# A change to a kernel

A Trainium2 kernel in raw Bass. Each change is traced through the code before it is run; then its result is given, and at the end why.

## The inputs

From the reference program:

~~~python
D_MODEL = 2048
BATCH = 1
SEQ = 256
DEPTH = 1
SB_HEADS = 4
SB_HEAD_DIM = 256
SB_WIDTH = SB_HEADS * SB_HEAD_DIM
Q_BLOCK = 128
K_BLOCK = 128
GM_GROUPS = 4
GM_CHUNK = 128
GM_WIDTH = 512
GM_GROUP_DIM = GM_WIDTH // GM_GROUPS
S5_WIDTH = 512
S5_GROUP_DIM = 16
S5_GROUPS = S5_WIDTH // S5_GROUP_DIM
S5_STATE = 64
S5_DT_MIN = 1e-3
S5_DT_MAX = 1e-1
N_BRANCH = 3
MEM_LEN = 256
X_HEADS = 4
X_HEAD_DIM = 128
X_WIDTH = X_HEADS * X_HEAD_DIM
FFN_HIDDEN = ((8 * D_MODEL + 3 * 256 - 1) // (3 * 256)) * 256
RMS_EPS = 1e-6
OFF_Q = SB_WIDTH
OFF_K = OFF_Q + SB_WIDTH
OFF_V = OFF_K + SB_WIDTH
OFF_GM = OFF_V + 2 * GM_WIDTH
OFF_S5 = OFF_GM + S5_WIDTH
N_IN = OFF_S5 + N_BRANCH * D_MODEL
kernel_name = "hybrid_sb_gmlp_s5_gated_block"
~~~

The reference program's inputs, by name, type and shape:

~~~text
x: float32 [1, 256, 2048]
mem: float32 [1, 256, 2048]
mix_pre_gain: float32 [1, 2048]
mix_post_gain: float32 [1, 2048]
w_in: float32 [1, 2048, 10752]
gm_v_gain: float32 [1, 512]
gm_w_s: float32 [1, 4, 128, 128]
gm_b_s: float32 [1, 4, 128]
s5_lam_re: float32 [1, 32, 64]
s5_lam_im: float32 [1, 32, 64]
s5_log_dt: float32 [1, 32]
s5_b_re: float32 [1, 32, 64, 16]
s5_b_im: float32 [1, 32, 64, 16]
s5_c_re: float32 [1, 32, 16, 64]
s5_c_im: float32 [1, 32, 16, 64]
s5_d: float32 [1, 512]
s5_w_glu: float32 [1, 512, 1024]
w_br_a: float32 [1, 1024, 2048]
w_br_b: float32 [1, 512, 2048]
w_br_c: float32 [1, 512, 2048]
w_out: float32 [1, 2048, 2048]
xattn_pre_gain: float32 [1, 2048]
xattn_post_gain: float32 [1, 2048]
mem_gain: float32 [1, 2048]
w_xq: float32 [1, 2048, 512]
w_xkv: float32 [1, 2048, 1024]
w_xo: float32 [1, 512, 2048]
ffn_pre_gain: float32 [1, 2048]
ffn_post_gain: float32 [1, 2048]
w_ffn_in: float32 [1, 2048, 11264]
w_ffn_out: float32 [1, 5632, 2048]
~~~

## The kernel

This version passes the check below. Parts that the changes do not touch are left out, as marked.

~~~python
from contextlib import ExitStack
import math
import concourse.bass as bass
from concourse import mybir
F32 = mybir.dt.float32
F32R = mybir.dt.float32r
BF16 = mybir.dt.bfloat16
ACT = mybir.ActivationFunctionType
ALU = mybir.AluOpType
AX = mybir.AxisListType
P = 128
HALVES = 2
SEQ = P * HALVES
D = 2048
NC = 512
KT = D // P
UK = 2
RING = 4
CU = KT // UK
# ... lines 20 to 24 left out
FFN = 5632
OFF_GATES = 3072 + 1024 + 512
OFF_S5 = 3072 + 1024
EPS = 1e-6
U_S5, U_PRE, U_PROJ, U_MID, U_GLU, U_GATE = 0, 8, 32, 96, 104, 108
U_BR, U_OUT, U_MK, U_XQ, U_MV = 172, 204, 236, 244, 252
U_XO, U_FI, U_FO, U_END = 260, 268, 444, 532
# ... lines 32 to 45 stand in the diff
TWO_PI = 2 * math.pi
PI_A = 6.28125
PI_B = 0.0019350051879882812
PI_C = TWO_PI - PI_A - PI_B
ROUND = 1.5 * 2 ** 23
PI_MAX = 3.1415925
class Chain:
    def __init__(self, engine, sem):
        self.engine, self.sem, self.count, self.offset = engine, sem, 0, 0
    def enter(self, reg, first, per):
        self.entered, self.per = self.count, per
        self.offset = (reg - first) * per if first else reg * per
    def leave(self, n):
        assert self.count - self.entered == self.per, (self.count - self.entered, self.per)
        self.count, self.offset = self.entered + n * self.per, 0
    def link(self, instruction):
        instruction.then_inc(self.sem, 1)
        self.count += 1
        self.engine.wait_ge(self.sem, self.offset + self.count)
def trunk(nc, units, x, x_t, mem, mem_t, columns, gm_ws_t, s5_b_t, s5_c_t, gm_v_gain,
          mix_post_gain, xattn_post_gain, ffn_post_gain, out):
    with ExitStack() as ctx:
        base = (nc.sbuf_base + 31) // 32 * 32
        KB = 1024
        def at(name, kb, shape, dt=F32):
            return nc.alloc_sbuf_tensor_at(name, [P] + shape, dt, offset=base + int(kb * KB))
        def ps(name, shape):
            return ctx.enter_context(nc.psum_tensor(name, shape, F32))
        def sem(name):
            return ctx.enter_context(nc.semaphore(name))
        raw = at("raw", 0, [RING, UK, NC])
        w_hi = at("w_hi", 16, [RING, UK, NC], F32R)
        w_lo = at("w_lo", 32, [RING, UK, NC], F32R)
        xT_hi = at("xT_hi", 48, [KT, SEQ], F32R)
        xT_lo = at("xT_lo", 64, [KT, SEQ], F32R)
# ... lines 81 to 156 left out
        hT_hi = at("hT_hi", 80, [FFN // P, SEQ], F32R)
        hT_lo = at("hT_lo", 124, [FFN // P, SEQ], F32R)
        silu_g = at("silu_g", 168, [HALVES, NC])
        hb = at("hb", 172, [HALVES, NC])
        hT_st = at("hT_st", 176, [HALVES, 4, 4, 32])
        h_blk = at("h_blk", 196, [HALVES, 4, 4, 32])
        xg = at("xg", 140, [HALVES, 4, 4, P])
# ... lines 164 to 169 stand in the diff
        ident = at("ident", 204.5, [P])
        lt = at("lt", 205, [P])
        gt = at("gt", 205.5, [P])
        le = at("le", 206, [P])
        ones = at("ones", 206.5, [P])
        cols = at("cols", 207, [P])
        ss = at("ss", 207.5, [4, HALVES, 4])
        inv = at("inv", 207.625, [8, HALVES])
# ... lines 178 to 181 left out
        acc = ps("acc", [P, HALVES, NC])
        side = ps("side", [P, 4, NC])
        tr = ps("tr", [P, 2, NC])
        def bank(b, h):
            return acc[:, h] if b == 0 else tr[:, h] if b == 3 else side[:, 2 * (b - 1) + h]
        w_landed = [sem(f"w_landed{i}") for i in range(RING)]
        hi_ready, lo_ready, unit_used = sem("hi_ready"), sem("lo_ready"), sem("unit_used")
        acc0_full = sem("acc0_full")
        acc_taken = [sem("acc0_taken"), sem("acc1_taken")]
        turned, turn_hi, turn_lo = sem("turned"), sem("turn_hi"), sem("turn_lo")
        inv_ready, rstd_ready = sem("inv_ready"), sem("rstd_ready")
# ... lines 193 to 218 left out
        mg_ready, xres_landed, gain_landed, mq_landed, m_raw_landed, mq_squared = (
            sem("mg_ready"), sem("xres_landed"), sem("gain_landed"), sem("mq_landed"), sem("m_raw_landed"),
            sem("mq_squared"))
        h_blocked = sem("h_blocked")
# ... lines 223 to 228 stand in the diff
        squared, x1_ready, x2_ready = sem("squared"), sem("x1_ready"), sem("x2_ready")
        k_turned, kx_ready, q_turned, qx_ready = sem("k_turned"), sem("kx_ready"), sem("q_turned"), sem("qx_ready")
        xz_done, xmax_ready, xexp_done, xp_ready, p_turned, pT_ready, xo_done, xo_hi, xo_lo = (
            sem("xz_done"), sem("xmax_ready"), sem("xexp_done"), sem("xp_ready"), sem("p_turned"),
            sem("pT_ready"), sem("xo_done"), sem("xo_hi"), sem("xo_lo"))
        y3_part, y3_std, out_ready, out_landed = sem("y3_part"), sem("y3_std"), sem("out_ready"), sem("out_landed")
        block = ctx.enter_context(nc.Block())
# ... lines 236 to 238 left out
        @block.sync
        def _(sp_):
            def load(u, slot):
                if not isinstance(u, int) or u >= RING:
                    sp_.wait_ge(lo_ready, u - (RING - 1))
                src = units[u] if isinstance(u, int) else units[bass.ds(u, 1)].rearrange("o p n -> (o p) n")
                sp_.dma_start(raw[:, slot].rearrange("p a b -> p (a b)"), src).then_inc(w_landed[slot], 16)
# ... lines 246 to 250 left out
            sp_.dma_start(x_raw[:, 1], x_t[0][:, SEQ:]).then_inc(xT_landed[0], 16)
            sp_.dma_start(raw[:, 0, 1], units[0][:, NC:]).then_inc(w_landed[0], 16)
            sp_.dma_start(x_raw[:, 2], x_t[1][:, 0:SEQ]).then_inc(xa_landed[1], 16)
            sp_.dma_start(raw[:, 1, 0], units[1][:, 0:NC]).then_inc(wa_landed[1], 16)
            sp_.dma_start(x_raw[:, 3], x_t[1][:, SEQ:]).then_inc(xT_landed[1], 16)
            sp_.dma_start(raw[:, 1, 1], units[1][:, NC:]).then_inc(w_landed[1], 16)
            for j in range(2, RING):
                load_x_turned(j)
                load(j, j)
            for j in range(RING, CU):
                load_x_turned(j)
                load(j, j % RING)
# ... lines 263 to 282 stand in the diff
            sp_.wait_ge(out_landed, 16 * len(OUT_PARTS))
        @block.gpsimd
        def _(pool):
# ... lines 286 to 368 left out
            g.dma_start(post_gain3[:], ffn_post_gain[0:1].to_broadcast([P, D])).then_inc(gain_landed, 16)
        @block.scalar
        def _(act):
# ... lines 372 to 375 left out
            def split(ub, qb, j):
                u = ub + j
                if isinstance(u, int) and u >= U_END:
                    return
                act.wait_ge(w_landed[j % RING], (qb + j // RING + 1) * 16)
# ... lines 381 to 412 stand in the diff
                else:
                    act.wait_ge(unit_used, u_last + 1)
            def take(g, u_last, dst, func, norm=None, b=0):
                for h in range(HALVES):
                    wait_acc(h, g, u_last)
                    src = bank(b, h)
                    d = dst(h)
                    if len(d.shape) == 3:
                        src = src.rearrange("p (b c) -> p b c", c=P)
                    a_.activation(d, src, func, scale=r_of(norm, h) if norm is not None else 1.0).then_inc(acc_taken[h], 1)
            def square(g, u_last, n, col, before, b=0):
                for h in range(HALVES):
                    wait_acc(h, g, u_last)
                    a_.activation(junk[:], bank(b, h), ACT.Square,
                                  accum_out=ss[:, n % 4, h, bass.ds(col, 1)]).then_inc(squared, 1)
                    act.wait_ge(squared, before + (h + 1))
# ... lines 429 to 444 left out
            def hidden_hi(i):
                act.wait_ge(hT_turned, i * 256)
                ks = bass.ds(i * 4 - 4, 4)
                a_.activation(hT_hi[:, ks].rearrange("p k (g c) -> p k g c", c=32),
                              hT_st[:].rearrange("p h b k c -> p k (h b) c"), ACT.Copy).then_inc(hT_hi_ready, 1)
# ... lines 450 to 708 left out
            act.wait_ge(rstd_ready, 6)
            def gate_half(i):
                for h in range(HALVES):
                    wait_acc(h, i * 2 + G_FI, i * 16 + (U_FI + 7))
                    a_.activation(silu_g[:, h], acc[:, h], ACT.Silu, scale=r_of(N_X2, h)).then_inc(acc_taken[h], 1)
            gate_half(0)
            for j in range(8, 16):
                if j == 9:
                    act.wait_ge(s_ready, 1)
                    a_.activation(S_hi[:].rearrange("p m q t -> p (m q t)"), S_f[:].rearrange("p m q t -> p (m q t)"),
                                  ACT.Copy).then_inc(s_hi, 1)
# ... lines 720 to 757 stand in the diff
        def _(dve):
            own = Chain(dve, dve_own)
            v_ = nc.vector
            def split(ub, j):
                u = ub + j
                if isinstance(u, int) and u >= U_END:
                    return
                s = j % RING
                dve.wait_ge(hi_ready, u + 1)
                v_.tensor_tensor(w_lo[:, s], raw[:, s], w_hi[:, s].bitcast(F32), ALU.subtract).then_inc(lo_ready, 1)
            def split_at(slot, v, hi=w_hi, lo=w_lo):
                dve.wait_ge(hi_ready, v + 1)
# ... lines 770 to 806 stand in the diff
                else:
                    dve.wait_ge(unit_used, u_last + 1)
            def turn_lo_parts(t, dst_hi, dst_lo, k0, gain=None, k0_gain=None):
                for b in range(2):
                    dve.wait_ge(turn_hi, t + b + 1)
                    if gain is None:
                        ks = bass.ds(k0 + 2 * b, 2)
                        last = v_.tensor_tensor(dst_lo[:, ks].rearrange("p k t -> p (k t)"), tr[:, b],
                                                dst_hi[:, ks].rearrange("p k t -> p (k t)").bitcast(F32), ALU.subtract)
                    else:
                        for k in range(2):
                            ks = bass.ds(k0 + (2 * b + k), 1)
                            last = v_.scalar_tensor_tensor(
# ... lines 820 to 823 left out
            def hidden_turn(i):
                if i == 1:
                    for h in range(HALVES):
                        dve.wait_ge(acc_taken[h], i * 2 + G_FI)
                else:
                    dve.wait_ge(hb_ready, i - 1)
                for h in range(HALVES):
                    last = v_.transpose(h_blk[:, h].rearrange("p a k c -> p k a c"),
                                        hb[:, h].rearrange("p (k a c) -> p k a c", k=4, a=4))
                last.then_inc(h_blocked, 1)
            def hidden_lo(i):
                dve.wait_ge(hT_hi_ready, i)
                ks = bass.ds(i * 4 - 4, 4)
                v_.tensor_tensor(hT_lo[:, ks].rearrange("p k (g c) -> p k g c", c=32),
                                 hT_st[:].rearrange("p h b k c -> p k (h b) c"),
                                 hT_hi[:, ks].rearrange("p k (g c) -> p k g c", c=32).bitcast(F32),
                                 ALU.subtract).then_inc(hT_ready, 1)
# ... lines 841 to 847 left out
            def gained(sq, dst, gain, col, b=0, norm=None):
                for h in range(HALVES):
                    dve.wait_ge(squared, sq + h)
                    if norm is not None and h == 1:
                        inverse(norm, D, 0)
                    v_.tensor_tensor(dst[:, h, bass.ds(col, NC)], bank(b, h), gain[:, bass.ds(col, NC)],
                                     ALU.mult).then_inc(acc_taken[h], 1)
# ... lines 855 to 1193 left out
            MX, NB, SUM, INV = range(4)
# ... lines 1195 to 1302 left out
            def x_sums_lo():
                dve.wait_ge(s_hi, 1)
                v_.tensor_tensor(S_lo[:].rearrange("p m q t -> p (m q t)"), S_f[:].rearrange("p m q t -> p (m q t)"),
                                 S_hi[:].rearrange("p m q t -> p (m q t)").bitcast(F32), ALU.subtract).then_inc(s_lo, 1)
            def product_first(h):
                wait_acc(h, G_FI + 1, U_FI + 15)
                dve.wait_ge(acc_taken[h], G_FI + 1)
                v_.scalar_tensor_tensor(hb[:, h], bank(1, h), rstd[:, N_X2, h:h + 1], silu_g[:, h],
                                        ALU.mult, ALU.mult).then_inc(acc_taken[h], 1)
            for j in range(8, 16):
                if j == 8:
# ... lines 1314 to 1332 stand in the diff
                for h in range(HALVES):
                    dve.wait_ge(acc_taken[h], i * 2 + (G_FI + 2))
# ... lines 1335 to 1400 stand in the diff
                    if half == h:
                        v_.scalar_tensor_tensor(xres[:, h, c0:c1], yg3[:, h, c0:c1], rstd[:, N_Y3, h:h + 1],
                                                xres[:, h, c0:c1], ALU.mult, ALU.add).then_inc(out_ready, 1)
        @block.tensor
        def _(pe):
            def chunk(ub, j0, g, units, hi, lo, side_step=None, first=True, last=True, k0=0, b=0, lag=1):
                for j in range(units):
                    s = (j0 + j) % RING
                    pe.wait_ge(lo_ready, ub + (j0 + j + 1))
                    for h in range(HALVES):
                        if first and j == 0 and lag:
                            pe.wait_ge(acc_taken[h], g + (1 - lag))
                        tok = slice(h * P, (h + 1) * P)
                        for k in range(UK):
                            kt = k0 + UK * j + k
                            begin, end = first and j == 0 and k == 0, last and j == units - 1 and k == UK - 1
# ... lines 1417 to 1636 left out
            for h in range(HALVES):
                pe.wait_ge(acc_taken[h], G_FI)
                for j in range(CU):
# ... lines 1640 to 1644 left out
                    mm = half_unit(0, h, xT_hi, xT_lo, UK * j, whi[:, j % RING], wlo[:, j % RING], j == 0, j == CU - 1)
                    if h == 1:
                        mm.then_inc(unit_used, 1)
                    elif j == CU - 1:
                        mm.then_inc(acc0_full, 1)
# ... lines 1650 to 1653 left out
            chunk(U_FI, CU, G_FI + 1, CU, xT_hi, xT_lo, b=1, lag=2)
            def pair_product(v, dst, hi, lo, begin, end):
                pe.wait_ge(lo_ready, v + 1)
                whi, wlo = w_hi[:, v % RING], w_lo[:, v % RING]
                for q in range(2):
                    pe.matmul(dst, hi(q), whi[:, q], start=(begin and q == 0), stop=False)
# ... lines 1660 to 1725 stand in the diff
    import concourse.bacc as _bacc
    from concourse import mybir as _mybir
    from concourse.bass_utils import run_bass_kernel_spmd as _run
    x = {name: _np.asarray(a) for name, a in inputs.items()}
    def column_chunk(w, col, k0=0, k1=None):
        part = w[0, k0 * P:None if k1 is None else k1 * P, col:col + NC]
        return part.reshape(-1, UK, P, NC).transpose(0, 2, 1, 3).reshape(-1, P, UK * NC)
    w_in = x["w_in"]
    gate = [column_chunk(w_in, OFF_GATES + c * NC) for c in range(12)]
    order = [column_chunk(w_in, OFF_S5), gate[8], gate[9], gate[10]]
    order += [column_chunk(w_in, c * NC) for c in range(8)]
    order += [gate[11]] + [column_chunk(x["s5_w_glu"], c * NC) for c in range(2)] + gate[:8]
    for i in range(4):
        order += [column_chunk(x[name], i * NC) for name in ("w_br_a", "w_br_b", "w_br_c")]
# ... lines 1740 to 1754 stand in the diff
        return a.reshape(-1, P).T
    def pair_column(a):
        return a.reshape(S5_PAIRS, 2 * STATE).T
# ... lines 1758 to 1764 left out
    for r, (b_part, c_part) in enumerate((("s5_b_re", "s5_c_re"), ("s5_b_im", "s5_c_im"))):
# ... lines 1766 to 1778 left out
    for name, a in laid.items():
        a = _np.ascontiguousarray(a)
        arrays[f"in_{name}"] = a
        args.append(nc.dram_tensor(f"in_{name}", a.shape, _mybir.dt.from_np(a.dtype), kind="ExternalInput").ap())
    args.append(nc.dram_tensor("out_0", (1, SEQ, D), F32, kind="ExternalOutput").ap())
# ... lines 1784 to 1786 left out
~~~

## The check

Each version is built for the chip and then run in the instruction-level simulator with its race detector on. The run must end, and the outputs must be finite and agree with the reference within bounds. A version can fail by a data race, a semaphore race, a deadlock, NaN or inf, wrong values, a read of memory that it has not written, or a refusal by the build. The simulator fills memory that was never written with NaN and refuses most reads of bytes that still belong to an earlier tile. The race detector takes semaphore waits and drains, with what follows from them, as order. Queue order serves between TensorE's matmuls and transposes, except in the row-tile case below; on another engine it does not order a compute instruction's write after an earlier compute instruction's read, whatever the distance. It also counts as data races, when nothing orders them, two engines on one PSUM bank and 32-partition quadrant, reads included; two matmuls from different row tiles of one tiling mode into one bank and quadrant; and two Pool instructions in which different Q7 cores both read or both write the same 16 partitions, the cores being counted from each operand's start partition. A wait on an engine's compute instruction covers its earlier compute instructions. Most reads of SBUF or PSUM bytes last written under another tensor's name are refused, padding included.

## Change 1, to the kernel above

~~~diff
--- before.py
+++ after.py
@@ -32,14 +32,51 @@
 G_S5, G_PRE, G_PROJ, G_MID, G_GLU, G_GATE, G_BR, G_OUT, G_MK, G_XQ, G_MV, G_XO, G_FI, G_FO = (
     0, 1, 4, 12, 13, 15, 23, 35, 39, 40, 41, 42, 46, 68)
 T_GLU, T_BR, T_X1 = 0, 2, 10
-FI_LOADS, FI_SPLITS, W_SPLITS = 16, 19, 7
-S_FI, S_FO, S_END = 284, 474, 562
-def pair_base(i):
+FI_SPLITS, FO_SPLITS, PAIRED = 19, 53, 3
+S_FI, S_FO, S_END = 284, 474, 580
+def late_units():
+    loads, steps = [], {}
+    free, rounds = [S_FI - 3 + k for k in range(RING)], [S_FI // RING] * RING
+    slot, pairs = 0, 0
+    def load():
+        nonlocal slot
+        s, slot = slot, (slot + 1) % RING
+        rounds[s] += 1
+        loads.append((S_FI + len(loads), s, free[s]))
+        return s, rounds[s] * 16
+    def plain(count):
+        for _ in range(count):
+            s, landed = load()
+            v = S_FI + len(steps)
+            steps[v] = ("plain", 0, 0, (s,), (landed,))
+            free[s] = v + 1
+    def pair():
+        nonlocal slot, pairs
+        v = S_FI + len(steps)
+        slots, landed = zip(*[load() for _ in range(4)])
+        for k in range(7):
+            steps[v + k] = ("pair", k, pairs, slots, landed)
+        for s, done in zip(slots, (7, 3, 5, 6)):
+            free[s] = v + done
+        slot, pairs = (slot + 1) % RING, pairs + 1
+    for _ in range(10):
+        plain(6)
+        pair()
+        plain(6)
+    for count in (12, 8, 4):
+        plain(count)
+        pair()
+    plain(8)
+    for count in (8, 8, 4):
+        plain(count)
+        pair()
+    plain(12)
+    assert len(steps) == S_END - S_FI
+    return loads, steps
+LATE_LOADS, LATE_STEPS = late_units()
+B11, B12, B22, B21 = range(4)
+def body_base(i):
     return S_FI + FI_SPLITS * (i - 1)
-def pair_slot(i, k):
-    return (k + i - 1) % RING
-def plain_slot(i, d):
-    return (d + i) % RING
 N_X, N_GM, N_Y1, N_MEM, N_X1, N_Y2, N_X2, N_Y3 = range(8)
 C_MIX, C_XAT, C_MEM, C_FFN, C_LRE, C_LIM, C_LDT, C_D, C_BS, C_END = 0, 16, 32, 48, 64, 80, 96, 112, 116, 120
 OUT_PARTS = ((0, 0, 1024), (0, 1024, 2048), (1, 0, 512), (1, 512, 1024), (1, 1024, 1536), (1, 1536, 2048))
@@ -164,6 +201,11 @@
         S_f = at("S_f", 156, [4, 2, P])
         S_hi = at("S_hi", 120, [4, 2, P], F32R)
         S_lo = at("S_lo", 164, [4, 2, P], F32R)
+        h_f = at("h_f", 48, [4, SEQ])
+        H_f = at("H_f", 52, [4, 2, P])
+        H_hi = [at(f"H_hi{k}", kb, [4, 2, P], F32R) for k, kb in enumerate((72, 168, 176))]
+        H_lo = [at(f"H_lo{k}", kb, [4, 2, P], F32R) for k, kb in enumerate((76, 172, 196))]
+        last_sum = at("last_sum", 168, [HALVES, NC])
         yg3 = at("yg3", 48, [HALVES, D])
         post_gain3 = at("post_gain3", 64, [D])
         junk = at("junk", 202.5, [NC])
@@ -223,6 +265,7 @@
         x2_scaled, s_ready, s_hi, s_lo = sem("x2_scaled"), sem("s_ready"), sem("s_hi"), sem("s_lo")
         t_ready, p1_copied, u_part, u_done, silu_ready, hb_ready = (
             sem("t_ready"), sem("p1_copied"), sem("u_part"), sem("u_done"), sem("silu_ready"), sem("hb_ready"))
+        hs_ready, hs_hi, hs_lo = sem("hs_ready"), sem("hs_hi"), sem("hs_lo")
         hT_turned, hT_hi_ready, hT_ready = sem("hT_turned"), sem("hT_hi_ready"), sem("hT_ready")
         y2_part, y2_std, x2_turned, x2_hi, x2_lo = (
             sem("y2_part"), sem("y2_std"), sem("x2_turned"), sem("x2_hi"), sem("x2_lo"))
@@ -263,20 +306,12 @@
             for j in range(CU, CU + 4):
                 load(j, j % RING)
                 load_x(j - CU)
-            with sp_.Fori(CU // RING + 1, (U_FI + FI_LOADS) // RING) as i:
+            with sp_.Fori(CU // RING + 1, S_FI // RING) as i:
                 for slot in range(RING):
                     load(i * RING + slot, slot)
-            def load_late(u, slot, splits):
+            for u, slot, splits in LATE_LOADS:
                 sp_.wait_ge(lo_ready, splits)
                 sp_.dma_start(raw[:, slot].rearrange("p a b -> p (a b)"), units[u]).then_inc(w_landed[slot], 16)
-            for i in range(1, 11):
-                u, v = U_FI + FI_LOADS * i, pair_base(i)
-                for k in range(4):
-                    load_late(u + k, pair_slot(i, k), v - 3 + k)
-                for d in range(12):
-                    load_late(u + 4 + d, plain_slot(i, d), v + (3, 5, 6, 7)[d] if d < 4 else v + d + 4)
-            for q in range(U_END - U_FO):
-                load_late(U_FO + q, (S_FO + q) % RING, S_FO + q - 3)
             for k, (h, c0, c1) in enumerate(OUT_PARTS):
                 sp_.wait_ge(out_ready, k + 1)
                 sp_.dma_start(out_v[:, h, c0:c1], xres[:, h, c0:c1]).then_inc(out_landed, 16)
@@ -381,32 +416,21 @@
                 if not isinstance(u, int) or u >= RING:
                     act.wait_ge(unit_used, u - (RING - 1))
                 a_.activation(w_hi[:, j % RING], raw[:, j % RING], ACT.Copy).then_inc(hi_ready, 1)
-            def split_at(slot, round_, v, dst=w_hi, need=None):
-                act.wait_ge(w_landed[slot], round_ * 16)
-                act.wait_ge(unit_used, v - (RING - 1) if need is None else need)
-                a_.activation(dst[:, v % RING], raw[:, slot], ACT.Copy).then_inc(hi_ready, 1)
             def split_first(j, need, dst=w_hi):
-                split_at(j % RING, U_FI // RING + j // RING + 1, U_FI + j, dst, need)
-            def split_out(q):
-                if q < U_END - U_FO:
-                    split_at((S_FO + q) % RING, U_FO // RING + q // RING + 1, S_FO + q)
-            def split_in(i, j):
-                if j >= FI_SPLITS:
-                    if i == 10:
-                        split_out(j - FI_SPLITS)
-                    else:
-                        split_in(i + 1, j - FI_SPLITS)
+                act.wait_ge(w_landed[j % RING], (U_FI // RING + j // RING + 1) * 16)
+                act.wait_ge(unit_used, need)
+                a_.activation(dst[:, j % RING], raw[:, j % RING], ACT.Copy).then_inc(hi_ready, 1)
+            def split_late(v):
+                if v >= S_END:
                     return
-                v, turn = pair_base(i) + j, (U_FI + FI_LOADS * i) // RING + 1
-                if j >= W_SPLITS:
-                    d = j - W_SPLITS
-                    split_at(plain_slot(i, d), turn + 1 + d // RING, v)
-                elif j in (0, 4, 5):
-                    split_at(pair_slot(i, {0: 0, 4: 2, 5: 3}[j]), turn, v)
+                kind, k, n, slots, landed = LATE_STEPS[v]
+                block = 0 if kind == "plain" else (B11, B11, B12, B11, B22, B21, B11)[k]
+                if kind == "plain" or k in (0, 4, 5):
+                    act.wait_ge(w_landed[slots[block]], landed[block])
                 else:
-                    act.wait_ge(t_ready, 4 * i - 4 + {1: 1, 2: 2, 3: 3, 6: 4}[j])
-                    act.wait_ge(unit_used, v - (RING - 1))
-                    a_.activation(w_hi[:, v % RING], raw[:, pair_slot(i, 1 if j == 2 else 0)], ACT.Copy).then_inc(hi_ready, 1)
+                    act.wait_ge(t_ready, 4 * n + {1: 1, 2: 2, 3: 3, 6: 4}[k])
+                act.wait_ge(unit_used, v - (RING - 1))
+                a_.activation(w_hi[:, v % RING], raw[:, slots[block]], ACT.Copy).then_inc(hi_ready, 1)
             def wait_acc(h, g, u_last):
                 if h == 0:
                     act.wait_ge(acc0_full, g + 1)
@@ -720,38 +744,56 @@
                 if j < 12:
                     split_first(j + RING, U_FI + j + 1)
                 else:
-                    split_in(1, j - 12)
+                    split_late(U_FI + j + RING)
             def ffn_in(i):
                 for j in range(FI_SPLITS):
-                    if j == 8:
-                        act.wait_ge(unit_used, pair_base(i) + 1)
+                    if j == 12:
+                        act.wait_ge(unit_used, body_base(i) + 7)
                         if i == 1:
                             act.wait_ge(acc_taken[1], G_FI + 2)
                         else:
                             act.wait_ge(hb_ready, i - 1)
                         a_.activation(silu_g[:, 0], side[:, 2], ACT.Copy).then_inc(p1_copied, 1)
-                    if j == 13:
+                    if j == 15:
+                        hidden_hi(i)
+                    if j == 17:
                         for h in range(HALVES):
                             act.wait_ge(acc_taken[h], i * 2 + (G_FI + 1))
                             a_.activation(silu_g[:, h], silu_g[:, h], ACT.Silu, scale=r_of(N_X2, h)).then_inc(silu_ready, 1)
-                    split_in(i, j + RING)
-                    if j == 14:
-                        hidden_hi(i)
+                    split_late(body_base(i) + j + RING)
             for i in range(1, 11):
                 ffn_in(i)
             preload(3, ACT.Sqrt)
-            for n in range(4):
-                for j in range(22 * n, 22 * n + 22):
-                    if j == 14:
-                        hidden_hi(11)
-                    if j == 22 * n + 21 and n < 3:
-                        square(G_FO + n, S_FO + j, N_Y3, n, 34 + 2 * n, n % 2)
-                    split_out(j + RING)
+            def y3_square(n, h, src):
+                act.wait_ge(acc_taken[h], G_FO + n + 1)
+                a_.activation(junk[:], src, ACT.Square, accum_out=ss[:, N_Y3 % 4, h, n:n + 1]).then_inc(squared, 1)
+                act.wait_ge(squared, 34 + 2 * n + h + 1)
+            for q in range(2 * FO_SPLITS):
+                pair, r = q // FO_SPLITS, q % FO_SPLITS
+                if q in (4, 7, 21):
+                    k = (4, 7, 21).index(q)
+                    if k == 1:
+                        act.wait_ge(h_blocked, 11)
+                    if k == 2:
+                        act.wait_ge(hT_ready, 11)
+                    act.wait_ge(hs_ready, k + 1)
+                    a_.activation(H_hi[k][:].rearrange("p m q t -> p (m q t)"), H_f[:].rearrange("p m q t -> p (m q t)"),
+                                  ACT.Copy).then_inc(hs_hi, 1)
+                if q == 15:
+                    hidden_hi(11)
+                if q in (45, 94):
+                    act.wait_ge(unit_used, S_FO + (39 if pair == 0 else 88))
+                    act.wait_ge(hs_ready, 3)
+                    act.wait_ge(hs_lo, 3)
+                    a_.activation(yg3[:, 0, 2 * pair * NC:(2 * pair + 1) * NC], side[:, 2], ACT.Copy).then_inc(p1_copied, 1)
+                if q in (51, 57, 102):
+                    n = {51: 0, 57: 1, 102: 2}[q]
+                    for h in range(HALVES):
+                        y3_square(n, h, yg3[:, h, n * NC:(n + 1) * NC])
+                split_late(S_FO + q + RING)
             act.wait_ge(y3_part, 1)
             for h in range(HALVES):
-                wait_acc(h, G_FO + 3, S_END - 1)
-                a_.activation(junk[:], bank(1, h), ACT.Square, accum_out=ss[:, N_Y3 % 4, h, 3:4]).then_inc(squared, 1)
-                act.wait_ge(squared, 41 + h)
+                y3_square(3, h, last_sum[:, h])
                 a_.activation(rstd[:, N_Y3, h:h + 1], ss[:, N_Y3 % 4, h, 3:4], ACT.Sqrt, scale=1.0 / D,
                               bias=inv[:, N_Y3, h:h + 1]).then_inc(y3_std, 1)
         @block.vector
@@ -770,37 +812,33 @@
                 v_.tensor_tensor(lo[:, v % RING], raw[:, slot], hi[:, v % RING].bitcast(F32), ALU.subtract).then_inc(lo_ready, 1)
             def split_first(j, hi=w_hi, lo=w_lo):
                 split_at(j % RING, U_FI + j, hi, lo)
-            def split_out(q):
-                if q < U_END - U_FO:
-                    split_at((S_FO + q) % RING, S_FO + q)
-            def split_in(i, j):
-                if j >= FI_SPLITS:
-                    if i == 10:
-                        split_out(j - FI_SPLITS)
-                    else:
-                        split_in(i + 1, j - FI_SPLITS)
+            def difference(dst, minuend, subtrahend):
+                v_.tensor_tensor(raw[:, dst], raw[:, minuend], raw[:, subtrahend], ALU.subtract).then_inc(t_ready, 1)
+            def split_late(v):
+                if v >= S_END:
                     return
-                turn = 16 * ((U_FI + FI_LOADS * i) // RING + 1)
-                b11, b12, b22, b21 = (pair_slot(i, k) for k in range(4))
-                def difference(n, dst, minuend, subtrahend):
-                    if n > 1:
-                        dve.wait_ge(t_ready, 4 * i - 5 + n)
-                    v_.tensor_tensor(raw[:, dst], raw[:, minuend], raw[:, subtrahend], ALU.subtract).then_inc(t_ready, 1)
-                if j == 1:
-                    dve.wait_ge(lo_ready, pair_base(i) + 1)
-                    dve.wait_ge(w_landed[b12], turn)
-                    difference(1, b11, b12, b11)
-                    dve.wait_ge(w_landed[b22], turn)
-                    difference(2, b12, b22, b12)
-                if j == 2:
-                    dve.wait_ge(lo_ready, pair_base(i) + 2)
-                    difference(3, b11, b22, b11)
-                if j == 5:
-                    dve.wait_ge(lo_ready, pair_base(i) + 4)
-                    dve.wait_ge(w_landed[b21], turn)
-                    difference(4, b11, b21, b11)
-                slot = plain_slot(i, j - W_SPLITS) if j >= W_SPLITS else (b11, b11, b12, b11, b22, b21, b11)[j]
-                split_at(slot, pair_base(i) + j)
+                kind, k, n, slots, landed = LATE_STEPS[v]
+                if kind == "plain":
+                    split_at(slots[0], v)
+                    return
+                b11, b12, b22, b21 = slots
+                if k == 1:
+                    dve.wait_ge(lo_ready, v)
+                    dve.wait_ge(w_landed[b12], landed[B12])
+                    difference(b11, b12, b11)
+                    dve.wait_ge(w_landed[b22], landed[B22])
+                    dve.wait_ge(t_ready, 4 * n + 1)
+                    difference(b12, b22, b12)
+                if k == 2:
+                    dve.wait_ge(lo_ready, v)
+                    dve.wait_ge(t_ready, 4 * n + 2)
+                    difference(b11, b22, b11)
+                if k == 5:
+                    dve.wait_ge(lo_ready, v - 1)
+                    dve.wait_ge(t_ready, 4 * n + 3)
+                    dve.wait_ge(w_landed[b21], landed[B21])
+                    difference(b11, b21, b11)
+                split_at((b11, b11, b12, b11, b22, b21, b11)[k], v)
             def wait_acc(h, g, u_last):
                 if h == 0:
                     dve.wait_ge(acc0_full, g + 1)
@@ -1314,19 +1352,15 @@
                     x_sums()
                 if j == 10:
                     x_sums_lo()
-                if j == 15:
-                    dve.wait_ge(rstd_ready, 6)
-                    product_first(0)
                 if j < 12:
                     split_first(j + RING)
                 else:
-                    split_in(1, j - 12)
+                    split_late(U_FI + j + RING)
             def up_sum(i, h):
                 if h == 0:
-                    dve.wait_ge(acc0_full, i * 2 + G_FI + 2)
+                    dve.wait_ge(acc0_full, G_FI + 2 + i)
                 else:
-                    dve.wait_ge(unit_used, pair_base(i + 1))
-                    dve.wait_ge(u_done, i)
+                    dve.wait_ge(unit_used, body_base(i + 1))
                 v_.tensor_tensor(hb[:, h], bank(1, h), hb[:, h], ALU.add).then_inc(acc_taken[h], 1)
             def hidden_product(i):
                 dve.wait_ge(silu_ready, 2 * i)
@@ -1335,66 +1369,118 @@
                     last = v_.scalar_tensor_tensor(hb[:, h], hb[:, h], rstd[:, N_X2, h:h + 1], silu_g[:, h], ALU.mult, ALU.mult)
                 last.then_inc(hb_ready, 1)
             def gate_sum(i, h):
-                if h == 0:
-                    dve.wait_ge(acc0_full, i * 2 + G_FI + 1)
-                else:
-                    dve.wait_ge(unit_used, pair_base(i) + 13)
+                dve.wait_ge(unit_used, body_base(i) + 12 + h)
+                if h == 1:
+                    dve.wait_ge(u_done, i)
                 v_.tensor_tensor(silu_g[:, h], acc[:, h], silu_g[:, h], ALU.add).then_inc(acc_taken[h], 1)
+            def sum_p6(m, first, second):
+                dve.wait_ge(p1_copied, m)
+                v_.tensor_tensor(second, tr[:, 1], first, ALU.add).then_inc(u_part, 1)
+            def sums_p7_p5(m, second, third):
+                dve.wait_ge(u_part, 3 * m - 2)
+                v_.tensor_tensor(third, tr[:, 0], second, ALU.add).then_inc(u_part, 1)
+                dve.wait_ge(u_part, 3 * m - 1)
+                v_.tensor_tensor(second, side[:, 3], second, ALU.add).then_inc(u_part, 1)
+            def sum_p5(m, third, fourth):
+                dve.wait_ge(u_part, 3 * m)
+                v_.tensor_tensor(fourth, side[:, 3], third, ALU.add).then_inc(u_done, 1)
             def ffn_in(i):
                 for j in range(FI_SPLITS):
-                    if j == 4:
+                    if j == 0:
                         if i == 1:
+                            dve.wait_ge(rstd_ready, 6)
+                            product_first(0)
                             product_first(1)
                         else:
+                            up_sum(i - 1, 0)
                             up_sum(i - 1, 1)
-                    if j == 5 and i > 1:
+                    if j == 1 and i > 1:
                         hidden_product(i - 1)
-                    if j == 6:
+                    if j == 2:
                         hidden_turn(i)
-                    if j == 9:
-                        dve.wait_ge(unit_used, pair_base(i) + 4)
+                    if j == 13:
+                        dve.wait_ge(unit_used, body_base(i) + 10)
                         dve.wait_ge(h_blocked, i)
-                        dve.wait_ge(p1_copied, i)
-                        v_.tensor_tensor(hb[:, 0], tr[:, 1], silu_g[:, 0], ALU.add).then_inc(u_part, 1)
-                    if j == 10:
-                        dve.wait_ge(u_part, 3 * i - 2)
-                        v_.tensor_tensor(silu_g[:, 1], tr[:, 0], hb[:, 0], ALU.add).then_inc(u_part, 1)
-                        dve.wait_ge(u_part, 3 * i - 1)
-                        v_.tensor_tensor(hb[:, 0], side[:, 3], hb[:, 0], ALU.add).then_inc(u_part, 1)
-                    if j == 11:
-                        dve.wait_ge(u_part, 3 * i)
-                        v_.tensor_tensor(hb[:, 1], side[:, 3], silu_g[:, 1], ALU.add).then_inc(u_done, 1)
-                    if j == 12:
+                        sum_p6(i, silu_g[:, 0], hb[:, 0])
+                    if j == 14:
+                        sums_p7_p5(i, hb[:, 0], silu_g[:, 1])
+                    if j == 15:
+                        sum_p5(i, silu_g[:, 1], hb[:, 1])
                         gate_sum(i, 0)
+                    if j == 16:
                         gate_sum(i, 1)
-                    if j == 18:
-                        up_sum(i, 0)
-                    split_in(i, j + RING)
-                    if j == 14:
+                    if j == 17:
                         hidden_lo(i)
+                    split_late(body_base(i) + j + RING)
             for i in range(1, 11):
                 ffn_in(i)
-            for n in range(4):
-                for j in range(22 * n, 22 * n + 22):
-                    if j == 0:
-                        up_sum(10, 1)
-                    if j == 1:
-                        hidden_product(10)
-                    if j == 2:
-                        hidden_turn(11)
-                    if j == 15:
-                        hidden_lo(11)
-                    if j == 22 * n + 21 and n < 3:
-                        if n == 0:
-                            dve.wait_ge(gain_landed, 48)
-                        gained(35 + 2 * n, yg3, post_gain3, n * NC, n % 2)
-                    if j == 70:
-                        own.link(v_.tensor_reduce(inv[:, N_Y3], ss[:, N_Y3 % 4, :, 0:3], AX.X, ALU.add))
-                        v_.tensor_scalar(inv[:, N_Y3], inv[:, N_Y3], 1.0 / D, EPS, ALU.mult, ALU.add).then_inc(y3_part, 1)
-                    split_out(j + RING)
+            def hidden_sums(k):
+                own.link(v_.tensor_tensor(h_f[:].rearrange("p k t -> p (k t)"),
+                                          hT_hi[:, 4 * k:4 * k + 4].rearrange("p k t -> p (k t)").bitcast(F32),
+                                          hT_lo[:, 4 * k:4 * k + 4].rearrange("p k t -> p (k t)").bitcast(F32), ALU.add))
+                v = h_f[:].rearrange("p (q e) (h t) -> p e h q t", e=2, h=2)
+                own.link(v_.tensor_tensor(H_f[:, 0], v[:, 0, 1], v[:, 1, 1], ALU.add))
+                own.link(v_.tensor_tensor(H_f[:, 1], H_f[:, 0], v[:, 0, 0], ALU.subtract))
+                v_.tensor_tensor(H_f[:, 2], v[:, 0, 0], v[:, 0, 1], ALU.subtract)
+                v_.tensor_tensor(H_f[:, 3], v[:, 1, 0], H_f[:, 1], ALU.subtract).then_inc(hs_ready, 1)
+            def hidden_sums_lo(k):
+                dve.wait_ge(hs_hi, k + 1)
+                v_.tensor_tensor(H_lo[k][:].rearrange("p m q t -> p (m q t)"), H_f[:].rearrange("p m q t -> p (m q t)"),
+                                 H_hi[k][:].rearrange("p m q t -> p (m q t)").bitcast(F32), ALU.subtract).then_inc(hs_lo, 1)
+            def y3_part_of(n, h):
+                return yg3[:, h, n * NC:(n + 1) * NC]
+            def y3_sum(n, h, ready):
+                dve.wait_ge(unit_used, ready)
+                v_.tensor_tensor(y3_part_of(n, h), bank(n % 2, h), y3_part_of(n, h), ALU.add).then_inc(acc_taken[h], 1)
+            def y3_gained(n):
+                dve.wait_ge(gain_landed, 48)
+                for h in range(HALVES):
+                    dve.wait_ge(squared, 34 + 2 * n + h + 1)
+                    v_.tensor_tensor(y3_part_of(n, h), y3_part_of(n, h), post_gain3[:, n * NC:(n + 1) * NC], ALU.mult)
+            for q in range(2 * FO_SPLITS):
+                pair = q // FO_SPLITS
+                n0, m = 2 * pair, 11 + pair
+                if q == 0:
+                    up_sum(10, 0)
+                    up_sum(10, 1)
+                if q == 1:
+                    hidden_product(10)
+                if q == 2:
+                    hidden_turn(11)
+                if q in (3, 5, 20):
+                    hidden_sums((3, 5, 20).index(q))
+                if q in (4, 7, 21):
+                    hidden_sums_lo((4, 7, 21).index(q))
+                if q == 19:
+                    hidden_lo(11)
+                if q in (46, 95):
+                    dve.wait_ge(unit_used, S_FO + (42 if pair == 0 else 91))
+                    sum_p6(m, y3_part_of(n0, 0), y3_part_of(n0 + 1, 0))
+                if q in (47, 96):
+                    sums_p7_p5(m, y3_part_of(n0 + 1, 0), y3_part_of(n0, 1))
+                if q in (48, 97):
+                    sum_p5(m, y3_part_of(n0, 1), y3_part_of(n0 + 1, 1))
+                if q in (49, 100):
+                    dve.wait_ge(u_done, m)
+                    for h in range(HALVES):
+                        y3_sum(n0, h, S_FO + q)
+                if q == 53:
+                    for h in range(HALVES):
+                        y3_sum(1, h, S_FO + q)
+                if q in (55, 72, 103):
+                    y3_gained({55: 0, 72: 1, 103: 2}[q])
+                if q == 104:
+                    own.link(v_.tensor_reduce(inv[:, N_Y3], ss[:, N_Y3 % 4, :, 0:3], AX.X, ALU.add))
+                    v_.tensor_scalar(inv[:, N_Y3], inv[:, N_Y3], 1.0 / D, EPS, ALU.mult, ALU.add).then_inc(y3_part, 1)
+                split_late(S_FO + q + RING)
             for h in range(HALVES):
-                dve.wait_ge(squared, 41 + h)
-                own.link(v_.tensor_tensor(yg3[:, h, 3 * NC:], bank(1, h), post_gain3[:, 3 * NC:], ALU.mult))
+                if h == 0:
+                    dve.wait_ge(acc0_full, G_FI + 13)
+                else:
+                    dve.wait_ge(unit_used, S_END)
+                v_.tensor_tensor(last_sum[:, h], bank(1, h), y3_part_of(3, h), ALU.add).then_inc(acc_taken[h], 1)
+                dve.wait_ge(acc_taken[h], G_FO + 4)
+                own.link(v_.tensor_tensor(yg3[:, h, 3 * NC:], last_sum[:, h], post_gain3[:, 3 * NC:], ALU.mult))
                 dve.wait_ge(y3_std, h + 1)
                 own.link(v_.reciprocal(rstd[:, N_Y3, h:h + 1], rstd[:, N_Y3, h:h + 1]))
                 for half, c0, c1 in OUT_PARTS:
@@ -1660,66 +1746,92 @@
                     pe.matmul(dst, hi(q), wlo[:, q], start=False, stop=False)
                     mm = pe.matmul(dst, lo(q), whi[:, q], start=False, stop=(end and q == 1))
                 mm.then_inc(unit_used, 1)
-            def x_block(e, h):
+            def block_of(hi, lo, g, e, h):
                 tok = slice(h * P, (h + 1) * P)
-                return (lambda q: xT_hi[:, 2 * q + e, tok]), (lambda q: xT_lo[:, 2 * q + e, tok])
-            def x_sum(m):
-                return (lambda q: S_hi[:, m, q]), (lambda q: S_lo[:, m, q])
-            def plain_units(v, b, kt0, first):
-                for j in range(6):
+                return (lambda q: hi[:, 4 * g + 2 * q + e, tok]), (lambda q: lo[:, 4 * g + 2 * q + e, tok])
+            def sum_of(hi, lo, m):
+                return (lambda q: hi[:, m, q]), (lambda q: lo[:, m, q])
+            def pair_products(v, hi, lo, g, s_hi_, s_lo_, x12_free, first, last):
+                pair_product(v, side[:, 2], *block_of(hi, lo, g, 0, 0), first, last)
+                pair_product(v + 1, side[:, 3], *sum_of(s_hi_, s_lo_, 0), first, last)
+                pair_product(v + 2, tr[:, 0], *sum_of(s_hi_, s_lo_, 2), first, last)
+                pair_product(v + 3, tr[:, 1], *sum_of(s_hi_, s_lo_, 1), first, last)
+                if x12_free is not None:
+                    pe.wait_ge(acc_taken[0], x12_free)
+                pair_product(v + 4, side[:, 0], *sum_of(s_hi_, s_lo_, 3), x12_free is not None, False)
+                pair_product(v + 5, acc[:, 0], *block_of(hi, lo, g, 1, 0), False, x12_free is not None)
+                pair_product(v + 6, acc[:, 1], *block_of(hi, lo, g, 1, 1), False, x12_free is not None)
+            def plain_units(v, count, b, hi, lo, kt0, begins=(None, None), last=False):
+                for j in range(count):
                     pe.wait_ge(lo_ready, v + j + 1)
                     whi, wlo = w_hi[:, (v + j) % RING], w_lo[:, (v + j) % RING]
                     for h in range(HALVES):
-                        if h == 1 and j == 0 and first is not None:
-                            pe.wait_ge(acc_taken[1], first)
+                        if j == 0 and begins[h] is not None:
+                            pe.wait_ge(acc_taken[h], begins[h])
                         tok = slice(h * P, (h + 1) * P)
                         for k in range(UK):
                             kt = kt0 + UK * j + k
-                            pe.matmul(bank(b, h), xT_hi[:, kt, tok], whi[:, k],
-                                      start=(h == 1 and j == 0 and k == 0 and first is not None), stop=False)
-                            pe.matmul(bank(b, h), xT_hi[:, kt, tok], wlo[:, k], start=False, stop=False)
-                            mm = pe.matmul(bank(b, h), xT_lo[:, kt, tok], whi[:, k], start=False, stop=(j == 5 and k == 1))
-                        if h == 0 and j == 5:
+                            pe.matmul(bank(b, h), hi[:, kt, tok], whi[:, k],
+                                      start=(j == 0 and k == 0 and begins[h] is not None), stop=False)
+                            pe.matmul(bank(b, h), hi[:, kt, tok], wlo[:, k], start=False, stop=False)
+                            mm = pe.matmul(bank(b, h), lo[:, kt, tok], whi[:, k], start=False,
+                                           stop=(last and j == count - 1 and k == 1))
+                        if h == 0 and last and b == 1 and j == count - 1:
                             mm.then_inc(acc0_full, 1)
                     mm.then_inc(unit_used, 1)
-            pe.wait_ge(s_lo, 1)
             for i in range(1, 11):
-                v = pair_base(i)
-                if i > 1:
+                v, taken = body_base(i), i * 2 + G_FI
+                plain_units(v, 6, 0, xT_hi, xT_lo, 4, (taken - 1, taken - 1))
+                if i == 1:
+                    pe.wait_ge(s_lo, 1)
+                else:
                     pe.wait_ge(u_done, i - 1)
-                pair_product(v, side[:, 2], *x_block(0, 0), True, True)
-                pair_product(v + 1, side[:, 3], *x_sum(0), True, True)
-                pair_product(v + 2, tr[:, 0], *x_sum(2), True, True)
-                pair_product(v + 3, tr[:, 1], *x_sum(1), True, True)
-                pe.wait_ge(acc_taken[0], i * 2 + G_FI)
-                pair_product(v + 4, side[:, 0], *x_sum(3), True, False)
-                pair_product(v + 5, acc[:, 0], *x_block(1, 0), True, False)
-                pe.wait_ge(acc_taken[1], i * 2 + (G_FI - 1))
-                pair_product(v + 6, acc[:, 1], *x_block(1, 1), True, False)
-                plain_units(v + W_SPLITS, 0, 4, None)
-                plain_units(v + W_SPLITS + 6, 1, 4, i * 2 + G_FI)
+                pair_products(v + 6, xT_hi, xT_lo, 0, S_hi, S_lo, taken, True, True)
+                plain_units(v + 13, 6, 1, xT_hi, xT_lo, 4, (None, taken), True)
+            def out_plain(q, count, n, g, begins=(None, None), last=False):
+                plain_units(S_FO + q, count, n, hT_hi, hT_lo, 4 * g, begins, last)
+            def out_pair(q, k, pair):
+                pe.wait_ge(hs_lo, k + 1)
+                pe.wait_ge(u_done, 10 + pair)
+                pair_products(S_FO + q, hT_hi, hT_lo, k, H_hi[k], H_lo[k], None, k == 0, k == PAIRED - 1)
             pe.wait_ge(hT_ready, 10)
-            for n in range(4):
-                units_in_order = 18 if n == 3 else 20
-                chunk(S_FO - 2, 22 * n + 2, G_FO + n, units_in_order, hT_hi, hT_lo, last=False, b=n % 2, lag=2)
-                if n == 0:
-                    pe.wait_ge(hT_ready, 11)
-                if n < 3:
-                    chunk(S_FO - 2, 22 * n + 22, G_FO + n, 2, hT_hi, hT_lo, first=False, k0=20 * UK, b=n % 2)
+            out_plain(0, 6, 0, 3, (G_FO - 1, G_FO - 1))
+            out_plain(6, 6, 1, 3, (G_FO, G_FO))
+            out_pair(12, 0, 0)
+            out_plain(19, 4, 0, 6)
+            out_plain(23, 4, 1, 6)
+            out_pair(27, 1, 0)
+            out_plain(34, 2, 0, 8)
+            out_plain(36, 2, 1, 8)
+            out_pair(38, 2, 0)
+            pe.wait_ge(hT_ready, 11)
+            out_plain(45, 4, 0, 9, last=True)
+            out_plain(49, 4, 1, 9, last=True)
+            out_plain(53, 4, 0, 3, (G_FO + 1, G_FO + 1))
+            out_plain(57, 4, 1, 3, (G_FO + 2, G_FO + 2))
+            out_pair(61, 0, 1)
+            out_plain(68, 4, 0, 5)
+            out_plain(72, 4, 1, 5)
+            out_pair(76, 1, 1)
+            out_plain(83, 2, 0, 7)
+            out_plain(85, 2, 1, 7)
+            out_pair(87, 2, 1)
+            out_plain(94, 6, 0, 8, last=True)
+            out_plain(100, 2, 1, 8)
             for h in range(HALVES):
                 tok = slice(h * P, (h + 1) * P)
-                for j in range(18, 22):
-                    s = (S_FO + 66 + j) % RING
+                for j in range(4):
+                    v = S_FO + 102 + j
                     if h == 0:
-                        pe.wait_ge(lo_ready, S_FO + 66 + j + 1)
+                        pe.wait_ge(lo_ready, v + 1)
                     for k in range(UK):
-                        kt = UK * j + k
-                        pe.matmul(bank(1, h), hT_hi[:, kt, tok], w_hi[:, s, k], start=False, stop=False)
-                        pe.matmul(bank(1, h), hT_hi[:, kt, tok], w_lo[:, s, k], start=False, stop=False)
-                        mm = pe.matmul(bank(1, h), hT_lo[:, kt, tok], w_hi[:, s, k], start=False, stop=(j == 21 and k == 1))
+                        kt = 36 + UK * j + k
+                        pe.matmul(bank(1, h), hT_hi[:, kt, tok], w_hi[:, v % RING, k], start=False, stop=False)
+                        pe.matmul(bank(1, h), hT_hi[:, kt, tok], w_lo[:, v % RING, k], start=False, stop=False)
+                        mm = pe.matmul(bank(1, h), hT_lo[:, kt, tok], w_hi[:, v % RING, k], start=False, stop=(j == 3 and k == 1))
                     if h == 1:
                         mm.then_inc(unit_used, 1)
-                    elif j == 21:
+                    elif j == 3:
                         mm.then_inc(acc0_full, 1)
 def kernel(**inputs):
     import numpy as _np
@@ -1740,15 +1852,19 @@
     order += [column_chunk(x["w_out"], i * NC) for i in range(4)]
     order += [column_chunk(x["w_xkv"], 0), column_chunk(x["w_xq"], 0), column_chunk(x["w_xkv"], NC)]
     order += [column_chunk(x["w_xo"], i * NC) for i in range(4)]
+    def blocks_of(left, right, g):
+        tiles = [[part[2 * g:2 * g + 2].reshape(2, P, UK, NC)[:, :, e].transpose(1, 0, 2).reshape(1, P, UK * NC) for e in range(2)]
+                 for part in (left, right)]
+        return [tiles[0][0], tiles[1][0], tiles[1][1], tiles[0][1]]
     for i in range(11):
-        pair = [column_chunk(x["w_ffn_in"], c + i * NC) for c in (0, FFN)]
-        if i:
-            blocks = [[part[0:2].reshape(2, P, UK, NC)[:, :, e].transpose(1, 0, 2).reshape(1, P, UK * NC) for e in range(2)]
-                      for part in pair]
-            order += [blocks[0][0], blocks[1][0], blocks[1][1], blocks[0][1], pair[0][2:], pair[1][2:]]
-        else:
-            order += pair
-    order += [column_chunk(x["w_ffn_out"], i * NC) for i in range(4)]
+        left, right = [column_chunk(x["w_ffn_in"], c + i * NC) for c in (0, FFN)]
+        order += [left[2:]] + blocks_of(left, right, 0) + [right[2:]] if i else [left, right]
+    for m, (plain, end) in enumerate((((3, 6, 6, 8, 8, 9), 9), ((3, 5, 5, 7, 7, 8), 8))):
+        left, right = [column_chunk(x["w_ffn_out"], (2 * m + c) * NC) for c in range(2)]
+        for g in range(3):
+            k0, k1 = 2 * plain[2 * g], 2 * plain[2 * g + 1]
+            order += [left[k0:k1], right[k0:k1]] + blocks_of(left, right, g)
+        order += [left[2 * end:], right[2 * end:]]
     def turned(a):
         return a[0].T.reshape(KT, P, SEQ).transpose(1, 0, 2)
     def column(a):
~~~

### Trace

1. Hunks in order.
- Constants: FI_SPLITS 19, FO_SPLITS 53, S_END 580, and `late_units()` for loads and steps.
- Allocations: h_f 48, H_f 52, H_hi at 72/168/176, H_lo at 76/172/196, last_sum 168.
- Semaphores: hs_ready, hs_hi, hs_lo.
- Sync: the Fori bound and the late loads.
- ACT: split_late, body positions, H_hi copies, p1 copies into yg3, y3_square.
- DVE: split_late, sums, hidden_sums, y3_sum, and the tail with last_sum.
- PE: bodies reordered to 6 plain, 7 paired, 6 plain; the output projection uses pairs on acc, side and tr; acc0_full is incremented more rarely.
- Host: weight order.

2. Do the schedule counts agree? Each body has 6+7+6 = 19 steps, so 190 steps give 284+190 = 474 = S_FO. The output has 12+7+8+7+4+7+8 = 53, then 8+7+8+7+4+7+12 = 53, so 580. Loads are 160+88 = 248, and 284+248 = 532 = U_END. The Fori bound is 284//4 = 71, the same as the old (268+16)//4. These agree.

3. Are raw slots reused safely? A pair frees its slots at v+7, v+3, v+5, v+6. B12's last reader is step 2 (lo_ready v+3), B22's is step 4, B21's is step 5, and b11's is step 6. The first load of slot k waits for 281+k, the split of unit 280+k. In split_late, `difference(b12, b22, b12)` follows a t_ready wait of 4n+1. The step 5 difference waits lo_ready v-1, which covers step 3's read of b11. Nothing is open.

4. Is the algebra right? The slots hold B12-B11, B22-B12, B22-(B12-B11), and B21 minus that. They meet sums 0, 2, 1 and x22. The H_f rows are A21+A22, that minus A11, A11-A21, and A12 minus row 1. side2 = P1, side3 = P5, tr0 = P7, tr1 = P6. P3 goes to side0, P2 to acc0, and -P4 to acc1. The sums build P1+P6+P5 and P1+P6+P7+P5 for the right outputs and P1+P6+P7 for left h=1. Host `blocks_of` takes K tiles 4g+2q+e, as `block_of` does. The values fit.

5. K coverage, pair 0: tiles 0..11 in pairs, then 12..23, 24..31, 32..35, 36..43. Pair 1: 12..19, 20..27, 28..31, then left 32..43 in six units, and right 32..35 plus `kt = 36 + UK * j + k`. All 44 tiles are met for each output.

6. Do the new tensors overwrite live bytes? h_f at q 3 covers xT_hi. At q 0 `up_sum(10, 1)` waits unit_used 474, so the PE's xT reads are over, and H_hi0/H_lo0 in xT_lo follow through hs_ready 1. H_hi1 covers silu_g and H_lo1 covers hb: ACT waits h_blocked 11, incremented after hidden_product(10) and the transposes, and DVE gets there through hs_hi 2. H_hi2 covers hT_st and waits hT_ready 11. H_lo2 covers h_blk, whose turning DMA is behind hT_turned and hT_hi_ready 11. All are closed by printed waits. The sums read hT blocks 1 to 3, written long before unit 474.

7. Is H_f rewritten while read? hidden_sums(1) begins with `own.link`, whose wait covers hidden_sums_lo(0)'s read; ACT's read is behind hs_hi 1. The h_f rewrite is behind hs_hi 1, which came through hs_ready 1. yg3 later covers h_f and H_f. ACT waits hs_ready 3 and hs_lo 3 first, and DVE follows through p1_copied.

8. Body trips. For i = 1, base 284: units 284..289 go to acc, the pair is 290..296, and units 297..302 go to side. P1 is read at unit_used 291, the first paired product. gate_sum(1, 0) waits base+12, after the acc0 product at base+11; h = 1 waits base+13. For i = 5 and i = 10 the offsets are the same. hidden_product(i-1) at j 1 needs silu_ready 2(i-1), given at ACT's j 17 of the earlier body, after DVE's j 15 and 16. No cycle is seen.

9. Output trips. At q 46, unit_used S_FO+42 covers P6 of the third pair (38..44). At q 49 the wait for S_FO+49 is met by units 45..48, already split. At q 53, S_FO+53 is met, and PE's unit 57 waits for acc_taken G_FO+2 from there. Pair 61 waits u_done 11, given at q 48. At q 94, S_FO+88 follows unit 87. At q 100 the n = 2 sums wait S_FO+100. These run on.

10. Now acc0_full. Its new condition is `if h == 0 and last and b == 1 and j == count - 1`. The first pair of FFN groups leaves it at G_FI+2, which product_first's `wait_acc(h, G_FI + 1, ...)` confirms. Ten bodies call plain_units with b = 1 and last True, giving G_FI+12; up_sum(10, 0) waits `G_FI + 2 + i` = G_FI+12. Then `out_plain(49, 4, 1, 9, last=True)` also has b = 1 and last True, so it raises the count to G_FI+13 at unit S_FO+52. `out_plain(94, ..., 0, ...)` has b = 0 and `out_plain(100, 2, 1, 8)` is not last. The tail's `elif j == 3: mm.then_inc(acc0_full, 1)` makes G_FI+14.

11. The DVE tail waits `dve.wait_ge(acc0_full, G_FI + 13)` for h = 0 and then reads `bank(1, h)`, side[:, 0]. Output 1's end met that value, half the projection earlier. Does another wait cover it? DVE's last splits (q 101, v = S_FO+105) wait hi_ready, for which ACT waited unit_used S_FO+102. That stops before the tail units 102..105. y3_gained(2) waits squared, which rests on the n = 2 sums at S_FO+100. The reduce at q 104 uses own.link only. The h = 1 branch waits S_END, but comes after the h = 0 read. PE's h = 0 matmuls of units 102..105 write side[:, 0] and wait only for lo_ready, up to S_END. Nothing orders them before the DVE read. The PSUM page calls a PE write beside a VectorE read of one bank and quadrant a collision.

12. Weighing: the printed waits leave last_sum[:, 0] reading side bank 0 while the tail accumulates into it, on every schedule. The value would also be partial, but the race detector should report the access first. No earlier deadlock, unwritten read or illegal operand was found; left-out lines remain unseen. The forecast is a data race between VectorE and TensorE at the last output chunk.

Verdict before the run: it fails with a data race (chance of passing: 4 in 100).

### Result

The version failed with a data race.

~~~text
PsumBankConflict: PSUM bank conflict (core 0): DVE READ(side) and the earlier PE WRITE(side) both use PSUM bank 2, partitions 0-31, and nothing orders them: the earlier instruction is PE instruction #6558 and engine DVE is only synchronized with PE instructions through #6538.
Prior Instruction I-11756 :  PE Matmult out=[dt.float32@side_set:[[2048, 128], [1, 512]]] in=[dt.float32r@w_lo_51_set+3072:[[4096, 128], [1, 512]], dt.float32r@hT_hi_130_set+10752:[[11264, 128], [1, 128]]] start_tensor_calc=False stop_tensor_calc=False tile_size=(128, 128) tile_position=(0, 0) 
Current Instruction I-5797 : DVE TensorTensor wait:S[acc0_full]>=59 out=[dt.float32@last_sum_148_set:[[1024, 128], [1, 512]]] in=[dt.float32@side_set:[[2048, 128], [1, 512]], dt.float32@yg3_149_set+1536:[[4096, 128], [1, 512]]] op=AluOpType.add  update:S[acc0_taken]++1
~~~

## Trying a fix

Steps 10 and 11 found this fault: the message's `S[acc0_full]>=59` is `G_FI + 13` with G_FI 46, which `out_plain(49, ..., last=True)` already supplies. The tail increment is number 60, so the wait has to ask for `G_FI + 14`; the other printed `acc0_full` waits count correctly.

~~~diff
--- before.py
+++ after.py
@@ -1476,5 +1476,5 @@
             for h in range(HALVES):
                 if h == 0:
-                    dve.wait_ge(acc0_full, G_FI + 13)
+                    dve.wait_ge(acc0_full, G_FI + 14)
                 else:
                     dve.wait_ge(unit_used, S_END)
~~~

Increment 60 sits on the last h = 0 matmul of the tail, so the wait covers every write to `side[:, 0]`; the following matmuls write another bank. PE needs only splits that DVE issues before this wait, so no cycle arises. `acc_taken` reaches G_FO + 4 and `squared` 42 as their waits ask. What remains is a fault hidden behind the old stop, in the few last instructions or in the output values. Chance of passing: 91 in 100.

The patched version passed the check.

The run confirms the cause and that 60 is reached: the patched version passed the check, though it was not run on a chip. The patch cures the fault. It adds only the order that the read needs, since units 102 to 105 of h = 0 still write `bank(1, 0)`, and the h = 1 matmuls may still overlap that read. No part of the change is given up.

## Why change 1 failed

The deciding rule is the bank rule of the check, which the PSUM page also gives: a PE write and a DVE read of one bank and quadrant need an order between them. Previously the final DVE read followed `squared`, behind ACT's `wait_acc(h, G_FO + 3, S_END - 1)`; the change removed that route.

On a chip (not run) the harm is real: the read could take a partial sum, and that page says overlapping access raises `PSUM_COLLISION` with wrong data.

The trace in hindsight. The trace's forecast was right. Steps 10 and 11 decided it and hold: the counts 48, 58, 59 and 60 stand when recounted, and the other waits stop at S_FO+102. Step 12 goes too far with "on every schedule": the read is unordered, so on some schedules it could also come outside the tail's writes. Step 6 rested in part on the turning DMA, whose issuing lines are left out, so its "All are closed by printed waits" says more than the print shows, and step 10's G_FI+2 was inferred from `wait_acc(h, G_FI + 1, ...)`. The patched version's wait for 60 is both met and free of the race, which fits a final count of exactly 60. Since only this wait was changed, the doubts closed in steps 2 to 9, on slots, algebra, overlays and deadlock, are settled for the simulator. No second fault showed.

To carry over. When a change alters which groups increment a shared counter, recount every increment up to each wait constant, especially the last, and check that the target is reached only by the increment of the matmul that completes the bank being read, or of a later one on that engine.
